# Deeper prefetch of the input rows in the first normalisation phase: three row buffers, relocated normalised tiles and a reordered start of the load queue

A Trainium2 kernel in raw Bass, reviewed for correctness before it was run.

## The reference

~~~python
import math
import jax, jax.numpy as jnp
from jax import lax
import numpy as np
D_MODEL = 1024
BATCH = 1
SEQ = 1024
DEPTH = 1
DEC_BATCH = 1
DEC_SEQ = 512
PAST_LEN = 128
N_META = 16
GRID_W = 64
HEAD_DIM = 64
NA_HEADS = 8
NA_WIDTH = NA_HEADS * HEAD_DIM
NA_MAX_KH = 8
NA_KW = 16
DIFF_HEADS = 4
DIFF_WIDTH = DIFF_HEADS * 2 * HEAD_DIM
MIX_WIDTH = NA_WIDTH + DIFF_WIDTH
PROJ_WIDTH = 3 * NA_WIDTH + 3 * DIFF_WIDTH
Q_BLOCK = 128
ROPE_THETA = 10000.0
N_EXPERTS = 16
EC_CAPACITY_FACTOR = 2
D_FF_EXPERT = 2048
RMS_EPS = 1e-6
SUBLN_EPS = 1e-5
kernel_name = 'hymba_na_diffattn_ec_encoder'
def _rmsnorm(x, g, eps=RMS_EPS):
    x32 = x.astype(jnp.float32)
    y = x32 * lax.rsqrt(jnp.mean(x32 * x32, axis=-1, keepdims=True) + eps)
    return (y * g.astype(jnp.float32)).astype(x.dtype)
def _rotary(t, cos, sin):
    half = t.shape[-1] // 2
    t32 = t.astype(jnp.float32)
    t1, t2 = t32[..., :half], t32[..., half:]
    c = cos[None, :, None, None, :]
    s = sin[None, :, None, None, :]
    return jnp.concatenate([t1 * c - t2 * s, t2 * c + t1 * s], axis=-1).astype(t.dtype)
def _neighbourhood_attention(q, k, v, rpb, meta_bias):
    B, L, H, dh = q.shape
    n_real = L - N_META
    rows = n_real // GRID_W
    kh = min(NA_MAX_KH, rows)
    scale = dh ** -0.5
    qm, km, vm = q[:, :N_META], k[:, :N_META], v[:, :N_META]
    qg = q[:, N_META:].reshape(B, rows, GRID_W, H, dh)
    kg = k[:, N_META:].reshape(B, rows, GRID_W, H, dh)
    vg = v[:, N_META:].reshape(B, rows, GRID_W, H, dh)
    r_idx = jnp.arange(rows)
    row_start = jnp.clip(r_idx - kh // 2, 0, rows - kh)
    c_idx = jnp.arange(GRID_W)
    col_idx = jnp.clip(c_idx - NA_KW // 2, 0, GRID_W - NA_KW)[:, None] + jnp.arange(NA_KW)
    col_off = col_idx - c_idx[:, None] + NA_KW - 1
    mb = meta_bias.astype(jnp.float32)
    s_mm = jnp.einsum('bqhd,bkhd->bhqk', qm, km).astype(jnp.float32) * scale + mb[None, :, None, :]
    out_meta = jnp.einsum('bhqk,bkhd->bqhd', jax.nn.softmax(s_mm, axis=-1).astype(v.dtype), vm)
    def row_fn(args):
        qr, r, rs = args
        kr = lax.dynamic_slice_in_dim(kg, rs, kh, axis=1)[:, :, col_idx]
        vr = lax.dynamic_slice_in_dim(vg, rs, kh, axis=1)[:, :, col_idx]
        row_off = rs + jnp.arange(kh) - r + NA_MAX_KH - 1
        bias = rpb[:, row_off[:, None, None], col_off[None]]
        bias = bias.transpose(0, 2, 1, 3).reshape(H, GRID_W, kh * NA_KW).astype(jnp.float32)
        s_loc = jnp.einsum('bqhd,bkqjhd->bhqkj', qr, kr).reshape(B, H, GRID_W, kh * NA_KW)
        s_loc = s_loc.astype(jnp.float32) * scale + bias[None]
        s_met = jnp.einsum('bqhd,bmhd->bhqm', qr, km).astype(jnp.float32) * scale + mb[None, :, None, :]
        p = jax.nn.softmax(jnp.concatenate([s_loc, s_met], axis=-1), axis=-1).astype(v.dtype)
        p_loc = p[..., :kh * NA_KW].reshape(B, H, GRID_W, kh, NA_KW)
        p_met = p[..., kh * NA_KW:]
        return (jnp.einsum('bhqkj,bkqjhd->bqhd', p_loc, vr)
                + jnp.einsum('bhqm,bmhd->bqhd', p_met, vm))
    out = lax.map(row_fn, (qg.transpose(1, 0, 2, 3, 4), r_idx, row_start))
    out = out.transpose(1, 0, 2, 3, 4).reshape(B, n_real, H, dh)
    return jnp.concatenate([out_meta, out], axis=1).reshape(B, L, H * dh)
def _diff_attention(q, k, v, lam, lambda_init, subln):
    B, L, H, _, dh = q.shape
    scale = dh ** -0.5
    def attend(qb):
        s = jnp.einsum('bqhcd,bkhcd->bhcqk', qb, k).astype(jnp.float32) * scale
        p = jax.nn.softmax(s, axis=-1)
        a = (p[:, :, 0] - lam * p[:, :, 1]).astype(v.dtype)
        return jnp.einsum('bhqk,bkhe->bqhe', a, v)
    n_real = L - N_META
    nblk = n_real // Q_BLOCK
    out_meta = attend(q[:, :N_META])
    qb = q[:, N_META:].reshape(B, nblk, Q_BLOCK, H, 2, dh).transpose(1, 0, 2, 3, 4, 5)
    out_real = lax.map(attend, qb).transpose(1, 0, 2, 3, 4).reshape(B, n_real, H, 2 * dh)
    o = jnp.concatenate([out_meta, out_real], axis=1)
    o = _rmsnorm(o, subln, SUBLN_EPS) * (1.0 - lambda_init)
    return o.reshape(B, L, H * 2 * dh)
def _expert_choice_ffn(h, w_router, w_gate, w_up, w_down):
    B, L, D = h.shape
    n_tok = B * L
    hf = h.reshape(n_tok, D)
    affinity = jax.nn.softmax((hf @ w_router).astype(jnp.float32), axis=-1)
    cap = EC_CAPACITY_FACTOR * n_tok // N_EXPERTS
    gate, idx = lax.top_k(affinity.T, cap)
    xe = hf[idx]
    a = jnp.einsum('ecd,edf->ecf', xe, w_gate)
    b = jnp.einsum('ecd,edf->ecf', xe, w_up)
    ye = jnp.einsum('ecf,efd->ecd', jax.nn.silu(a) * b, w_down) * gate[..., None].astype(h.dtype)
    out = jnp.zeros_like(hf).at[idx.reshape(-1)].add(ye.reshape(-1, D))
    return out.reshape(B, L, D)
def _layer(x, layer_idx, cos, sin, norm_mix, w_in, na_rpb, na_meta_bias, lambda_q1, lambda_k1,
           lambda_q2, lambda_k2, diff_subln, w_out, norm_ffn, w_router, w_gate, w_up, w_down):
    B, L, D = x.shape
    h = _rmsnorm(x, norm_mix)
    proj = h @ w_in
    splits = [NA_WIDTH, 2 * NA_WIDTH, 3 * NA_WIDTH, 3 * NA_WIDTH + DIFF_WIDTH, 3 * NA_WIDTH + 2 * DIFF_WIDTH]
    na_q, na_k, na_v, d_q, d_k, d_v = jnp.split(proj, splits, axis=-1)
    na_out = _neighbourhood_attention(na_q.reshape(B, L, NA_HEADS, HEAD_DIM),
                                      na_k.reshape(B, L, NA_HEADS, HEAD_DIM),
                                      na_v.reshape(B, L, NA_HEADS, HEAD_DIM),
                                      na_rpb, na_meta_bias)
    lambda_init = 0.8 - 0.6 * math.exp(-0.3 * layer_idx)
    lam = (jnp.exp(jnp.sum(lambda_q1.astype(jnp.float32) * lambda_k1.astype(jnp.float32)))
           - jnp.exp(jnp.sum(lambda_q2.astype(jnp.float32) * lambda_k2.astype(jnp.float32)))
           + lambda_init)
    dq = _rotary(d_q.reshape(B, L, DIFF_HEADS, 2, HEAD_DIM), cos, sin)
    dk = _rotary(d_k.reshape(B, L, DIFF_HEADS, 2, HEAD_DIM), cos, sin)
    dv = d_v.reshape(B, L, DIFF_HEADS, 2 * HEAD_DIM)
    diff_out = _diff_attention(dq, dk, dv, lam, lambda_init, diff_subln)
    x = x + jnp.concatenate([na_out, diff_out], axis=-1) @ w_out
    x = x + _expert_choice_ffn(_rmsnorm(x, norm_ffn), w_router, w_gate, w_up, w_down)
    return x
def _encode(x, meta_tokens, norm_mix, w_in, na_rpb, na_meta_bias, lambda_q1, lambda_k1, lambda_q2,
            lambda_k2, diff_subln, w_out, norm_ffn, w_router, w_gate, w_up, w_down, final_norm):
    B, T, D = x.shape
    L = N_META + T
    meta = jnp.broadcast_to(meta_tokens.astype(x.dtype)[None], (B, N_META, D))
    h = jnp.concatenate([meta, x], axis=1)
    pos = jnp.arange(L, dtype=jnp.float32)
    inv_freq = 1.0 / (ROPE_THETA ** (jnp.arange(0, HEAD_DIM, 2, dtype=jnp.float32) / HEAD_DIM))
    ang = pos[:, None] * inv_freq[None, :]
    cos, sin = jnp.cos(ang), jnp.sin(ang)
    for l in range(DEPTH):
        h = _layer(h, l, cos, sin, norm_mix[l], w_in[l], na_rpb[l], na_meta_bias[l], lambda_q1[l],
                   lambda_k1[l], lambda_q2[l], lambda_k2[l], diff_subln[l], w_out[l], norm_ffn[l],
                   w_router[l], w_gate[l], w_up[l], w_down[l])
    return _rmsnorm(h, final_norm)[:, N_META:]
def setup_inputs(seed: int = 0) -> dict:
    key = jax.random.key(seed)
    ks = jax.random.split(key, 20)
    f32 = jnp.float32
    nrm = lambda k, shape, s: jax.random.normal(k, shape, f32) * s
    return {
        'x_prompt': nrm(ks[0], (BATCH, SEQ, D_MODEL), 1.0),
        'x_sample': nrm(ks[1], (DEC_BATCH, DEC_SEQ, D_MODEL), 1.0),
        'meta_tokens': nrm(ks[2], (N_META, D_MODEL), 1.0),
        'norm_mix': 1.0 + nrm(ks[3], (DEPTH, D_MODEL), 0.01),
        'w_in': nrm(ks[4], (DEPTH, D_MODEL, PROJ_WIDTH), D_MODEL ** -0.5),
        'na_rpb': nrm(ks[5], (DEPTH, NA_HEADS, 2 * NA_MAX_KH - 1, 2 * NA_KW - 1), 0.02),
        'na_meta_bias': nrm(ks[6], (DEPTH, NA_HEADS, N_META), 0.02),
        'lambda_q1': nrm(ks[7], (DEPTH, HEAD_DIM), 0.1),
        'lambda_k1': nrm(ks[8], (DEPTH, HEAD_DIM), 0.1),
        'lambda_q2': nrm(ks[9], (DEPTH, HEAD_DIM), 0.1),
        'lambda_k2': nrm(ks[10], (DEPTH, HEAD_DIM), 0.1),
        'diff_subln': 1.0 + nrm(ks[11], (DEPTH, 2 * HEAD_DIM), 0.01),
        'w_out': nrm(ks[12], (DEPTH, MIX_WIDTH, D_MODEL), MIX_WIDTH ** -0.5),
        'norm_ffn': 1.0 + nrm(ks[13], (DEPTH, D_MODEL), 0.01),
        'w_router': nrm(ks[14], (DEPTH, D_MODEL, N_EXPERTS), D_MODEL ** -0.5),
        'w_gate': nrm(ks[15], (DEPTH, N_EXPERTS, D_MODEL, D_FF_EXPERT), D_MODEL ** -0.5),
        'w_up': nrm(ks[16], (DEPTH, N_EXPERTS, D_MODEL, D_FF_EXPERT), D_MODEL ** -0.5),
        'w_down': nrm(ks[17], (DEPTH, N_EXPERTS, D_FF_EXPERT, D_MODEL), D_FF_EXPERT ** -0.5),
        'final_norm': 1.0 + nrm(ks[18], (D_MODEL,), 0.01),
    }
def reference(x_prompt, x_sample, meta_tokens, norm_mix, w_in, na_rpb, na_meta_bias, lambda_q1,
              lambda_k1, lambda_q2, lambda_k2, diff_subln, w_out, norm_ffn, w_router, w_gate, w_up,
              w_down, final_norm):
    y_prompt = _encode(x_prompt, meta_tokens, norm_mix, w_in, na_rpb, na_meta_bias, lambda_q1,
                       lambda_k1, lambda_q2, lambda_k2, diff_subln, w_out, norm_ffn, w_router,
                       w_gate, w_up, w_down, final_norm)
    y_sample = _encode(x_sample, meta_tokens, norm_mix, w_in, na_rpb, na_meta_bias, lambda_q1,
                       lambda_k1, lambda_q2, lambda_k2, diff_subln, w_out, norm_ffn, w_router,
                       w_gate, w_up, w_down, final_norm)
    return (y_prompt, y_sample)
_drawn_inputs = setup_inputs
def setup_inputs(seed=0):
    import zlib
    import numpy as np
    out = dict(_drawn_inputs(seed))
    spreads = {}
    factors = {'norm_mix': 4.65,
     'na_rpb': 8.0,
     'na_meta_bias': 8.0,
     'lambda_k1': 14.103,
     'lambda_q2': 5.126,
     'lambda_k2': 8.0,
     'diff_subln': 6.807,
     'norm_ffn': 4.663,
     'final_norm': 33.461,
     'lambda_q1': 4.076}
    for name, (base, spread) in spreads.items():
        noise = np.random.default_rng([zlib.crc32(name.encode()), seed]).standard_normal(out[name].shape)
        drawn = base * np.exp(spread * noise) if base else spread * noise
        out[name] = __import__('jax').numpy.asarray(drawn.astype(out[name].dtype))
    for name, factor in factors.items():
        out[name] = (out[name] * factor).astype(out[name].dtype)
    return out
~~~

## The kernel before

This version passed the check below.

Parts that the change does not touch are left out, as marked.

~~~python
from contextlib import ExitStack
import numpy as np
import concourse.bass as bass
from concourse import mybir
f32 = mybir.dt.float32
f32r = mybir.dt.float32r
u32 = mybir.dt.uint32
ALU = mybir.AluOpType
ACT = mybir.ActivationFunctionType
AX = mybir.AxisListType
P = 128
D = 1024
KD = D // P
N_META = 16
GRID_W = 64
DH = 64
NA_HEADS = 8
N_PROMPT, N_SAMPLE = 1024, 512
N_REAL = N_PROMPT + N_SAMPLE
FULL = N_REAL // P
TAIL = 2 * N_META
NTOK = N_REAL + TAIL
NT = FULL + 1
PT = N_PROMPT // P
NA_W = 512
PROJ = 3072
UNITS = 4
N_EXP = 16
D_FF = 2048
CAP_P = 2 * (N_PROMPT + N_META) // N_EXP
CAP_S = 2 * (N_SAMPLE + N_META) // N_EXP
SLOTS = CAP_P + CAP_S
HS = SLOTS // 2
KH, KW = 8, 16
MASKED = -1e30
RMS_EPS, SUB_EPS = 1e-6, 1e-5
LAMBDA_INIT = 0.2
QCOLS = ((0, 384), (384, 768), (768, 1152), (1152, NTOK))
QMAX = NTOK - 1152
FCH = 256
NF = D_FF // P
PIECE = KD * FCH
GU = 2 * D_FF // FCH
PIECES = GU + KD
NRAW, NW = 4, 6
MIXR = 4
LEAD = 4
WIN, QW, QR = 32, 16, 8
WSTART = (0, 8, 24, 32)
KROWS = (12, 12, 8)
KCOLS = tuple(n * WIN for n in KROWS)
SLOT = sum(KCOLS) + 3 * N_META
BOFF = (0, KCOLS[0] + N_META, KCOLS[0] + KCOLS[1] + 2 * N_META)
PADR = 8
BROWS = 16
VCH = 24
SLOT_DMAS = 2 * 5 + 3
CREDIT = 1
PART = (N_PROMPT + N_META) // 2
LANES = 80
ROUNDS_P = -(-CAP_P // 8)
ROUNDS_S = -(-CAP_S // 8)
EARLY = ROUNDS_P - ROUNDS_S
def na_steps():
    out = []
    for ct, blocks in enumerate(((0,), (1, 2), (3,))):
        for block in blocks:
            for kind in range(3):
                out.append((ct, kind, block))
    return out + [(None, None, None)]
def diff_steps(last):
    prompt = [(t, P, P, 0, PT) for t in range(PT)]
    sample = [(t, P, P, PT, FULL - PT) for t in range(PT, FULL)]
    tails = [(FULL, TAIL, TAIL, PT, FULL - PT), (FULL, TAIL, N_META, 0, PT)]
    return tails + (prompt + sample if last else sample + prompt)
class Chain:
    def __init__(self, sem):
        self.sem, self.base, self.n, self.total = sem, 0, 0, 0
    def enter(self, i, per):
        self.per, self.base, self.n = per, self.total + i * per, 0
    def leave(self, turns):
        assert self.n == self.per, (self.n, self.per)
        self.total += turns * self.per
        self.base, self.n = self.total, 0
    def mark(self, ins):
        ins.then_inc(self.sem, 1)
        self.n += 1
# ... lines 88 to 92 left out
def build(nc, x_all, w_in, w_out, w_router, w_gate, w_up, w_down, rpb, meta_bias, lambdas, vecs,
          final_norm, rope, ident_in, flip_in, pair_mask, y):
    acc_d = nc.dram_tensor("residual_rows", (NTOK, D), f32, kind="Internal").ap()
    mix_d = nc.dram_tensor("mixed_heads", (NTOK, D), f32, kind="Internal").ap()
    h_d = nc.dram_tensor("normed_rows", (NTOK, D), f32, kind="Internal").ap()
    ROFF = 2 * KH - 1
    COFF = 2 * KW - 1
    FROWS = PADR + NA_HEADS * ROFF + PADR
    full_h = nc.dram_tensor("bias_full", (3, QW, FROWS, WIN), f32, kind="Internal")
    band_h = nc.dram_tensor("bias_band", (3, QW, NA_HEADS, BROWS, WIN), f32, kind="Internal")
    ctx = ExitStack()
    with ctx:
# ... lines 105 to 119 left out
        R = Region(start)
        ident = R("ident", [P, P])
        vec = R("vec", [P, 3 * KD])
        lam_off = R.off
# ... lines 124 to 130 left out
        ms2 = R("ms2", [P, 2, 1])
        rstd = R("rstd", [P, 2, 1])
        nmax = R("nmax", [P, 2, 2])
        mx0 = R("mx0", [P, 2, 1])
        ssum = R("ssum", [P, 4, 2])
        rec = R("rec", [P, 4, 2])
        gate_cur = R("gate_cur", [HS, 2])
        pmask = R("pmask", [2 * N_META, P])
        sr = R("sr", [P, 2, 1])
        idxT = R("idxT", [HS, 2, N_EXP], u32)
# ... lines 141 to 146 left out
        R = Region(const_end)
# ... lines 148 to 159 left out
        qTs += [R("qT1", [P, NTOK])]
        kTs += [R("kT1", [P, NTOK])]
        mix = R("mix", [P, MIXR, P])
        after_mix = R.off
        vT = R("vT", [P, QMAX])
        cos_off = R.off
        cos = R("cos", [P, N_PROMPT + N_META])
        sin = R("sin", [P, N_PROMPT + N_META])
        after_sin = R.off
        swp = R("swp", [P, QMAX])
        kind_off = R.off
        v0 = R("v0", [P, NT, P])
        after_v0 = R.off
        v_na = R("v_na", [P, VCH, P])
        v_meta = R("v_meta", [2 * N_META, P])
        e_na = R("e_na", [P, 2 * (KCOLS[0] + N_META)])
        et_na = R("et_na", [P, 2, KCOLS[0]])
        et_meta = R("et_meta", [2 * N_META, P])
        after_na = R.off
        bias = R("bias", [P, 2, 2 * SLOT])
        mask_fill = at("mask_fill", [P, 1024], fill_off)
        R = Region(after_v0)
        vs = [v0, R("v1", [P, NT, P])]
        e_df = R("e_df", [P, 2, 2, N_PROMPT + N_META])
        et_df = R("et_df", [P, 2, 9 * P])
        nsm = R("nsm", [P, 2, NT * N_META])
        nmm = R("nmm", [P, 2, NT])
        R = Region(after_v0)
        xt = R("xt", [P, 2, D])
        xn = R("xn", [P, 2, D])
        assert R.off <= after_na
        R = Region(late_off)
        h_full = R("h_full", [P, 2, KD, P])
        assert R.off <= after_mix
        R = Region(cos_off)
        junk = R("junk", [P, 2, D])
        assert R.off <= after_sin
        R = Region(const_end)
        w_out_sb = R("w_out_sb", [P, KD, D])
        wo_hi = R("wo_hi", [P, KD, D], f32r)
        wo_lo = R("wo_lo", [P, KD, D], f32r)
        w_rt = R("w_rt", [P, KD, N_EXP])
        assert R.off <= after_h
        R = Region(after_w)
        mixs = R("mixs", [P, 2, D])
        assert R.off <= late_off
        R = Region(after_h)
        mixT_hi = R("mixT_hi", [P, 2, KD, P], f32r)
        mixT_lo = R("mixT_lo", [P, 2, KD, P], f32r)
        xr = R("xr", [P, 2, D])
        assert R.off <= after_w
        R = Region(late_off)
        x2 = R("x2", [P, 2, D])
        xn2 = R("xn2", [P, 2, D])
        h2T = R("h2T", [P, 2, KD, P])
        aff_all = R("aff_all", [N_EXP, NTOK])
        aff = R("aff", [LANES, N_SAMPLE + N_META])
        junk2 = R("junk2", [P, 2, D])
        lg_e = R("lg_e", [P, 2, N_EXP])
        lg_a = R("lg_a", [P, 2, N_EXP])
        top_v = R("top_v", [LANES, 8 * ROUNDS_P])
        top_i = R("top_i", [LANES, 8 * ROUNDS_P], u32)
# ... lines 222 to 229 left out
        R = Region(const_end)
        raw = R("raw", [P, NRAW, PIECE])
        w_hi = R("w_hi", [P, NW, PIECE], f32r)
        w_lo = R("w_lo", [P, NW, PIECE], f32r)
        xg = R("xg", [HS, 2, D])
        xe = R("xe", [P, KD, 2, SLOTS], f32r)
        hid = R("hid", [P, NF, 2, SLOTS], f32r)
        part = R("part", [P, 2, 2, SLOTS])
        gusum = R("gusum", [P, 2, 2, SLOTS])
        sil = R("sil", [P, 2, SLOTS])
        hf = R("hf", [P, 2, SLOTS])
        y_part = R("y_part", [P, 2, SLOTS])
        yT = R("yT", [P, KD, SLOTS])
        ye = R("ye", [HS, 2, D])
        R = Region(const_end)
        g_fin = R("g_fin", [P, D])
        xf = R("xf", [P, FULL, D])
        yo = R("yo", [P, FULL, D])
        ms_f = R("ms_f", [P, FULL, 1])
        rstd_f = R("rstd_f", [P, FULL, 1])
        ps = ctx.enter_context(nc.psum_tensor("ps", [P, 8 * 512], f32))
        BANK = 512
        def sem(name):
            return ctx.enter_context(nc.semaphore(name))
        dve_own, act_own = sem("dve_own"), sem("act_own")
        const_in = sem("const_in")
        consts_dve = sem("consts_dve")
        vm_ready = sem("vm_ready")
        lam_dot, lam_exp = sem("lam_dot"), sem("lam_exp")
        x_in = [sem(f"x_in{b}") for b in range(2)]
        ss_ready, ms_ready, rstd_ready = sem("ss_ready"), sem("ms_ready"), sem("rstd_ready")
        xn_ready, xT_ready, h_ready = sem("xn_ready"), sem("xT_ready"), sem("h_ready")
        h_scaled, h_hi_done = sem("h_scaled"), sem("h_hi_done")
        w_qkv_in, pj_ready = [sem(f"w_qkv_in{j}") for j in range(3)], sem("pj_ready")
        wq_hi_done, wq_lo_done = sem("wq_hi_done"), sem("wq_lo_done")
        pj_evac, vt_ready, v_evac = sem("pj_evac"), sem("vt_ready"), sem("v_evac")
        vw_in = [sem(f"vw_in{b}") for b in range(4)]
        mix_out = [sem(f"mix_out{b}") for b in range(MIXR)]
        fill_ready, fill_in, diag_in = sem("fill_ready"), sem("fill_in"), sem("diag_in")
        band_in, bias_clear, tables_in = sem("band_in"), sem("bias_clear"), sem("tables_in")
        pmask_in = sem("pmask_in")
        mask_ready, bias_in = sem("mask_ready"), [sem(f"bias_in{b}") for b in range(2)]
        na_s, na_sb, na_e, na_t = sem("na_s"), sem("na_sb"), sem("na_e"), sem("na_t")
        na_et_a, na_et_d, na_o, na_mix = sem("na_et_a"), sem("na_et_d"), sem("na_o"), sem("na_mix")
        swp_in, qk_rot = sem("swp_in"), sem("qk_rot")
        df_ms, df_msn = sem("df_ms"), sem("df_msn")
        df_s, df_m, df_e, df_c = sem("df_s"), sem("df_m"), sem("df_e"), sem("df_c")
        df_t, df_et_a, df_et_d = sem("df_t"), sem("df_et_a"), sem("df_et_d")
        df_o, df_mix, df_sq = sem("df_o"), sem("df_mix"), sem("df_sq")
        wo_hi_done, wo_lo_done, mixT_hi_done = sem("wo_hi_done"), sem("wo_lo_done"), sem("mixT_hi_done")
        w_out_in, sub_ms, sub_rstd = sem("w_out_in"), sem("sub_ms"), sem("sub_rstd")
        mixs_in = [sem(f"mixs_in{b}") for b in range(2)]
        mixs_d, mT_ready, mT_evac = sem("mixs_d"), sem("mT_ready"), sem("mT_evac")
        xr_in = [sem(f"xr_in{b}") for b in range(2)]
        o_ready, x2_ready = sem("o_ready"), sem("x2_ready")
        x2_out = [sem(f"x2_out{b}") for b in range(2)]
        xn2_out = [sem(f"xn2_out{b}") for b in range(2)]
        ss2_ready, ms2_ready, rstd2_ready = sem("ss2_ready"), sem("ms2_ready"), sem("rstd2_ready")
# ... lines 288 to 316 left out
        CHUNKS = [(which, c) for which in range(3) for c in range(4)]
        NCH = len(CHUNKS)
        NA = na_steps()
        DFS = [diff_steps(u == UNITS - 1) for u in range(UNITS)]
        NS, DS = len(NA), len(DFS[0])
        ITERS = 2 * UNITS
        OCOL = P
        ROPES = 8
# ... lines 325 to 345 left out
        def chunk_of(uu, n):
            return (n % 3, n // 3) if uu == 0 else (n // 4, n % 4)
        def x_rows(t):
            return TAIL if t == FULL else P
        def main_at(a):
# ... lines 351 to 353 left out
        def exps(a, w):
            mid = KCOLS[0] + N_META
            return (slice(mid - N_META - w, mid), slice(mid, mid + N_META + w))[a]
        def key_chunks(kind, block):
            groups = ((2, 1, 0), (3, 2, 1), (5, 4))[kind]
            return [4 * g + block for g in groups]
        def turned(row):
            return PT * 2 - 1 - row if row < PT * 2 else PT * 2 + FULL * 2 - 1 - row
        FILLS = [(h, n, min(P, np_ - n)) for h, np_ in ((full_h, 3 * QW * FROWS * WIN // 1024),
                                                        (band_h, 3 * QW * NA_HEADS * BROWS * WIN // 1024))
                 for n in range(0, np_, P)]
        DIAGS = 5
        first_of = [min(s for s, x in enumerate(NA) if x[0] == ct) for ct in range(3)] + [NS]
        PAIRS = FULL // 2
        def c_tile(T):
            return FULL if T == 0 else T - 1
        FIRST = 4
        def c_rows(T):
            return TAIL if T == 0 else P
        w_in_v = w_in.rearrange("(k p) n -> p k n", p=P)
        w_out_v = w_out.rearrange("(k p) n -> p k n", p=P)
        def bcast(handle, off, dims):
            row = int(np.prod(handle.shape[1:]))
            return bass.AP(tensor=handle, offset=off, ap=[[row, handle.shape[0]]] + dims)
        @block.sync
        def _(sp):
            for b in range(2):
                sp.sem_inc(xn2_out[b], CREDIT)
            sp.dma_start(ident[:, :], ident_in).then_inc(const_in, 16)
            sp.dma_start(vec[:, :], vecs).then_inc(const_in, 16)
            sp.dma_start(lam4[:, :, :], lambdas.partition_broadcast(P)).then_inc(const_in, 16)
            def load_x(t):
                b, rows = t % 2, x_rows(t)
                if t >= 2:
                    sp.wait_ge(xn_ready, t - 1 + CREDIT)
                sp.dma_start(xt[0:rows, b, :], x_all[t * P:t * P + rows, :]).then_inc(x_in[b], 16)
            for t in range(2):
                load_x(t)
            def load_w(uu, j):
                if uu == 1:
                    sp.wait_ge(pj_ready, NCH - 2 + j + CREDIT)
                elif uu > 1:
                    sp.wait_ge(pj_ready, NCH * (uu - 1) + 4 * (j + 1) + CREDIT)
                kind, u = uu // UNITS, uu % UNITS
                col = (3 * kind + order(uu)[j]) * NA_W + u * P
                sp.dma_start(wqkv[:, j, :, :], w_in_v[:, :, col:col + P]).then_inc(w_qkv_in[j], 16)
            load_w(0, 0)
            sp.dma_start(pmask[:, :], pair_mask).then_inc(pmask_in, 16)
            load_x(2)
            load_w(0, 1)
            load_x(3)
            load_w(0, 2)
            load_x(4)
            sp.wait_ge(fill_ready, 1)
            for h, n, rows in FILLS:
                dst = bass.AP(tensor=h, offset=n * 1024, ap=[[1024, rows], [1, 1024]])
                sp.dma_start(dst, mask_fill[0:rows, :]).then_inc(fill_in, 16)
            load_x(5)
            def diagonal(ct, c, n, k0, off):
                src = bass.AP(tensor=rpb.tensor, offset=PADR * COFF + off, ap=[[0, n], [COFF, NA_HEADS * ROFF], [1, KW]])
                dst = bass.AP(tensor=full_h, offset=((ct * QW + c) * FROWS + PADR) * WIN + k0,
                              ap=[[FROWS * WIN + 1, n], [WIN, NA_HEADS * ROFF], [1, KW]])
                sp.dma_start(dst, src).then_inc(diag_in, 16)
            def edge(ct, c, n, k0):
                row0 = PADR - (n - 1)
                rows = NA_HEADS * ROFF + n - 1
                src = bass.AP(tensor=rpb.tensor, offset=row0 * COFF + KW - 1 - c, ap=[[COFF - 1, n], [COFF, rows], [1, KW]])
                dst = bass.AP(tensor=full_h, offset=((ct * QW + c) * FROWS + row0) * WIN + k0,
                              ap=[[(FROWS + 1) * WIN, n], [WIN, rows], [1, KW]])
                sp.dma_start(dst, src).then_inc(diag_in, 16)
            half = KW // 2
            load_x(6)
            sp.wait_ge(fill_in, 16 * len(FILLS))
            edge(0, 0, half, 0)
            diagonal(0, half, QW - half, 0, half - 1)
            load_x(7)
            diagonal(1, 0, QW, 0, half - 1)
            load_x(8)
            diagonal(2, 0, half + 1, half, half - 1)
            edge(2, half + 1, QW - half - 1, KW)
            load_x(9)
            load_x(10)
            sp.wait_ge(diag_in, 16 * DIAGS)
            src = bass.AP(tensor=full_h, offset=(PADR + 4) * WIN,
# ... lines 438 to 440 left out
            sp.dma_start(dst, src).then_inc(band_in, 16)
            load_x(11)
            load_x(12)
            def load_bias(i):
                u, ct, b = i // 3, i % 3, i % 2
# ... lines 446 to 490 left out
            for i in range(2):
                load_bias(i)
            load_w(1, 0)
            for block in range(4):
                load_windows(0, block)
            for j in range(1, 3):
                load_w(1, j)
            sp.dma_start(cos[:, :], rope[0]).then_inc(tables_in, 16)
            sp.dma_start(sin[:, :], rope[1]).then_inc(tables_in, 16)
            for u in range(UNITS):
                for s in range(NS + 2):
                    if u == UNITS - 1 and 0 <= s - 1 < ROPES:
                        swap_halves(0, s - 1)
                    if s in (4, 8, 12):
                        load_w(u + 2, s // 4 - 1)
                    if u < UNITS - 1:
                        for block in {7: (0, 1), 10: (2,), 13: (3,)}.get(s, ()):
# ... lines 508 to 530 left out
            def load_residual(T):
                b, rows, row = T % 2, c_rows(T), c_tile(T) * P
                if T >= 2:
                    sp.wait_ge(x2_ready, T - 1)
                sp.dma_start(xr[0:rows, b, :], x_all[row:row + rows, :]).then_inc(xr_in[b], 16)
            for u in range(UNITS):
                if u == UNITS - 1:
# ... lines 538 to 540 left out
                for s in range(DS + 3):
                    if u < UNITS - 1 and 0 <= s - 1 < ROPES:
                        swap_halves(u + 1, s - 1)
                    if u < UNITS - 2 and s in (4, 8, 12):
                        load_w(UNITS + u + 2, s // 4 - 1)
                    if 1 <= s - 2 < DS:
                        t, rows = DFS[u][s - 2][:2]
# ... lines 548 to 581 left out
                        c = n - GU
                        src = w_down[one, :, c * P:(c + 1) * P].rearrange("o (m p) n -> p (o m) n", p=P)
                        dst = raw[:, n % NRAW, :].rearrange("p (m n) -> p m n", n=P)
                    sp.dma_start(dst, src).then_inc(raw_in[n % NRAW], 16)
            load_expert(0, slice(0, 1), True)
            with sp.Fori(1, N_EXP) as e:
                load_expert(e, bass.ds(e, 1), False)
            sp.wait_ge(added, N_EXP + 1)
            sp.dma_start(g_fin[:, :], final_norm.partition_broadcast(P)).then_inc(g_in, 16)
            for n in range(FULL):
                sp.dma_start(xf[:, n, :], acc_d[n * P:(n + 1) * P, :]).then_inc(xf_in[n], 16)
            for n in range(FULL):
                sp.wait_ge(y3, n + 1)
                sp.dma_start(y[n * P:(n + 1) * P, :], yo[:, n, :]).then_inc(y_out, 16)
            sp.wait_ge(y_out, 16 * FULL)
        @block.scalar
        def _(act):
            own = Chain(act_own)
            def copy(out, in_, scale=1.0):
                return act.activation(out, in_, ACT.Copy, scale=scale)
            for started in (df_sq, affT_evac):
                act.sem_inc(started, CREDIT)
            act.wait_ge(lam_dot, 2)
            act.activation(lam_e[:, :], lam_s[:, :], ACT.Exp).then_inc(lam_exp, 1)
            def squares(t):
                b, rows = t % 2, x_rows(t)
                if t >= 2:
                    act.wait_ge(rstd_ready, t - 1 + CREDIT)
                act.wait_ge(x_in[b], 16 * (t // 2) + 16)
                act.activation(junk[0:rows, b, :], xt[0:rows, b, :], ACT.Square,
                               scale=D ** -0.5, accum_out=ms[0:rows, b, :]).then_inc(ss_ready, 1)
            def h_part(t):
                b, rows = t % 2, x_rows(t)
                act.wait_ge(h_scaled, t + 1 + CREDIT)
                copy(hT_hi[:, :, t * P:t * P + rows], h_full[:, b, :, 0:rows]).then_inc(h_hi_done, 1)
            def split_wq(uu, j):
                act.wait_ge(w_qkv_in[j], 16 * (uu + 1))
                for h in range(2):
                    ks = slice(4 * h, 4 * h + 4)
                    copy(wq_hi[:, j, ks, :], wqkv[:, j, ks, :]).then_inc(wq_hi_done, 1)
            def evac(uu, n, bank):
                slot, c = chunk_of(uu, n)
                which = order(uu)[slot]
                c0, c1 = QCOLS[c]
                off = bank * BANK
                act.wait_ge(pj_ready, NCH * uu + n + 1 + CREDIT)
                if which == 2:
                    act.wait_ge(vt_ready, 4 * uu + c)
                    copy(vT[:, 0:c1 - c0], ps[:, off:off + c1 - c0]).then_inc(pj_evac, 1)
                elif which == 1 and uu < UNITS:
                    for r in range(6 * c, 6 * c + 6):
                        at_k = turned(r) * GRID_W
                        ins = copy(kTs[uu % 2][:, at_k:at_k + GRID_W],
                                   ps[:, off + (r - 6 * c) * GRID_W:off + (r - 6 * c + 1) * GRID_W])
                    if c == 3:
                        ins = copy(kTs[uu % 2][:, N_REAL:NTOK], ps[:, off + N_REAL - c0:off + NTOK - c0])
                    ins.then_inc(pj_evac, 1)
                elif which == 1:
# ... lines 640 to 703 left out
            for u in range(UNITS):
                last = u == UNITS - 1
                for s in range(DS + 3 + last):
# ... lines 707 to 715 left out
                    if 0 <= n < DS:
# ... lines 717 to 719 left out
                        apart(act)
                        act.activation(e_sq[0:keep, n % 2, :], mix[0:keep, df_store(u, n) % MIXR, :], ACT.Square,
                                       accum_out=ms_d[0:keep, t, u:u + 1]).then_inc(df_sq, 1)
                    if s < DS:
# ... lines 724 to 759 left out
            def squares2(T):
                b, rows = T % 2, c_rows(T)
                act.wait_ge(x2_ready, T + 1)
                if T >= 2:
                    act.wait_ge(rstd2_ready, T - 1)
                act.activation(junk2[0:rows, b, :], x2[0:rows, b, :], ACT.Square,
                               scale=D ** -0.5, accum_out=ms2[0:rows, b, :]).then_inc(ss2_ready, 1)
            def normed(T):
# ... lines 768 to 770 left out
                if T >= 1:
                    act.wait_ge(h2_ready, T - 1 + CREDIT)
                copy(xn2[0:rows, b, :], x2[0:rows, b, :], rstd[0:rows, b, :]).then_inc(xn2_ready, 1)
            mix_hi(0)
            mix_hi(1)
# ... lines 776 to 843 left out
            for n in range(FULL):
                act.wait_ge(xf_in[n], 16)
                act.activation(yo[:, n, :], xf[:, n, :], ACT.Square,
                               scale=D ** -0.5, accum_out=ms_f[:, n, :]).then_inc(ss3, 1)
        @block.vector
        def _(dve):
            own = Chain(dve_own)
            for started in (xn_ready, h_scaled, wq_lo_done, v_evac, na_sb, na_mix, df_et_d, df_mix, sum_done,
                            yT_done):
                dve.sem_inc(started, CREDIT)
            dve.sem_inc(lo_done, NRAW)
            dve.memset(half_neg[:, :], -0.5).then_inc(consts_dve, 1)
            dve.memset(mask_fill[:, :], MASKED).then_inc(fill_ready, 1)
            dve.memset(bias[:, :, :], MASKED).then_inc(bias_clear, 1)
            dve.wait_ge(const_in, 16 * 3)
            for n in range(2):
                dve.tensor_tensor_reduce(out=lam4[:, 2 * n, :], in0=lam4[:, 2 * n, :], in1=lam4[:, 2 * n + 1, :],
                                         scale=1.0, scalar=0.0, op0=ALU.mult, op1=ALU.add,
                                         accum_out=lam_s[:, n:n + 1]).then_inc(lam_dot, 1)
            dve.wait_ge(lam_exp, 1)
            own.mark(dve.tensor_tensor(neglam[:, :], lam_e[:, 1:2], lam_e[:, 0:1], ALU.subtract))
            own.settle(dve)
            own.mark(dve.tensor_scalar(neglam[:, :], neglam[:, :], -LAMBDA_INIT, None, ALU.add))
            own.flat()
            def a_norm(t):
                b, rows = t % 2, x_rows(t)
                dve.wait_ge(rstd_ready, t + 1 + CREDIT)
                if t >= 2:
                    dve.wait_ge(xT_ready, t - 1 + CREDIT)
                dve.tensor_scalar(xn[0:rows, b, :], xt[0:rows, b, :], rstd[0:rows, b, :], None,
                                  ALU.mult).then_inc(xn_ready, 1)
            def a_scale(t):
                b, rows = t % 2, x_rows(t)
                dve.wait_ge(xT_ready, t + 1 + CREDIT)
                if t >= 2:
                    dve.wait_ge(h_ready, t - 1)
                src = ps[:, 2 * b * BANK:(2 * b + 2) * BANK].rearrange("p (k r) -> p k r", r=P)
                dve.tensor_tensor(h_full[:, b, :, 0:rows], src[:, :, 0:rows],
                                  bcast(vec, 0, [[1, KD], [0, rows]]), ALU.mult).then_inc(h_scaled, 1)
            def h_rest(t):
                b, rows = t % 2, x_rows(t)
                dve.wait_ge(h_hi_done, t + 1)
                cols = slice(t * P, t * P + rows)
                dve.tensor_tensor(hT_lo[:, :, cols], h_full[:, b, :, 0:rows], hT_hi[:, :, cols].bitcast(f32),
                                  ALU.subtract).then_inc(h_ready, 1)
            def split_wq(uu, j):
                for h in range(2):
                    ks = slice(4 * h, 4 * h + 4)
                    dve.wait_ge(wq_hi_done, 6 * uu + 2 * j + h + 1)
                    dve.tensor_tensor(wq_lo[:, j, ks, :], wqkv[:, j, ks, :], wq_hi[:, j, ks, :].bitcast(f32),
                                      ALU.subtract).then_inc(wq_lo_done, 1)
            def evac_v(uu, j):
                dst = vs[(uu - UNITS) % 2] if uu >= UNITS else v0
                dve.wait_ge(vt_ready, 4 * uu + j + 1)
                if j == 0 and 0 < uu <= UNITS:
                    for block in range(4):
                        dve.wait_ge(vw_in[block], 64 * uu)
                src = ps[:, 5 * BANK:6 * BANK].rearrange("p (j n) -> p j n", n=P)
# ... lines 902 to 941 left out
            for t in range(NT + 2):
# ... lines 943 to 950 left out
                if t in (5, 8, 11):
                    evac_v(0, (t - 5) // 3)
            dve.wait_ge(pmask_in, 16)
            dve.memset(ms_d[:, :, :], 1.0)
            evac_v(0, 3)
            split_wq(1, 0)
            for u in range(UNITS):
                if u > 0:
                    dve.wait_ge(na_o, NS * u)
                dve.wait_ge(v_evac, 4 * (u + 1) + CREDIT)
                dve.tensor_tensor(v_meta[:, :], v0[0:TAIL, FULL, :], pmask[:, :], ALU.mult).then_inc(vm_ready, 1)
                for s in range(NS + 2):
                    n = s - 2 if u < UNITS - 1 else s - 10
# ... lines 964 to 1290 left out
                    dve.tensor_tensor(yT[:, d, :], ps[:, off:off + SLOTS], y_part[:, d % 2, :],
                                      ALU.add).then_inc(yT_done, 1)
                result_rows(e, 1)
            dve.sem_inc(sum_done, 1)
            dve.sem_inc(yT_done, 1)
            dve.sem_inc(ye_d, 1)
            for n in range(LEAD - 1):
                split_lo(0, n)
            xe_lo_part(0)
            for e in range(N_EXP):
                expert(e, e == N_EXP - 1)
            dve.wait_ge(g_in, 16)
            for n in range(FULL):
                dve.wait_ge(rstd3, n + 1)
                dve.scalar_tensor_tensor(out=yo[:, n, :], in0=xf[:, n, :], scalar=rstd_f[:, n, :], in1=g_fin[:, :],
                                         op0=ALU.mult, op1=ALU.mult).then_inc(y3, 1)
        @block.tensor
        def _(pe):
            for started in (xT_ready, pj_ready, h2_ready):
                pe.sem_inc(started, CREDIT)
            pe.wait_ge(const_in, 16 * 3)
            def a_tile(t):
                b, rows = t % 2, x_rows(t)
                pe.wait_ge(xn_ready, t + 1 + CREDIT)
                if t >= 2:
                    pe.wait_ge(h_scaled, t - 1 + CREDIT)
                for k in range(KD):
                    off = 2 * b * BANK + k * P
                    ins = pe.transpose(ps[:, off:off + rows], xn[0:rows, b, k * P:(k + 1) * P], ident[0:rows, 0:rows])
                ins.then_inc(xT_ready, 1)
            def project(uu, n, half, bank, banks):
                p, c = chunk_of(uu, n)
                c0, c1 = QCOLS[c]
                if half == 0:
                    pe.wait_ge(wq_lo_done, 6 * uu + 2 * p + 2 + CREDIT)
                    if n >= banks:
                        pe.wait_ge(pj_evac, NCH * uu + n - banks + 1)
                off = bank * BANK
                for k in range(4 * half, 4 * half + 4):
                    for j, (wt, x) in enumerate(((wq_hi, hT_hi), (wq_hi, hT_lo), (wq_lo, hT_hi))):
                        ins = pe.matmul(ps[:, off:off + c1 - c0], wt[:, p, k, :], x[:, k, c0:c1],
                                        start=(k == 0 and j == 0), stop=(k == KD - 1 and j == 2))
                if half == 1:
                    ins.then_inc(pj_ready, 1)
            def v_rows(uu, j):
                pe.wait_ge(pj_evac, 3 * j + 1 if uu == 0 else NCH * uu + 4 * order(uu).index(2) + j + 1)
                if j > 0:
                    pe.wait_ge(v_evac, 4 * uu + j + CREDIT)
                c0, c1 = QCOLS[j]
                for n in range(3):
                    ins = pe.transpose(ps[:, 5 * BANK + n * P:5 * BANK + n * P + P], vT[:, n * P:n * P + P], ident[:, :])
                if j == 3:
                    ins = pe.transpose(ps[0:TAIL, 5 * BANK + 3 * P:6 * BANK], vT[:, 3 * P:3 * P + TAIL], ident[:, :])
                ins.then_inc(vt_ready, 1)
            ets = [sum(1 for x in NA[:n + 1] if x[1] is not None) for n in range(NS)]
            per_a = ets[-1]
            for t in range(3):
# ... lines 1348 to 1359 left out
            for u in range(UNITS):
# ... lines 1361 to 1383 left out
                def transposed(n):
# ... lines 1385 to 1388 left out
                    if kind is None:
                        apart(pe)
                        pe.transpose(ps[0:2 * N_META, 3 * BANK:3 * BANK + TAIL], e_na[0:TAIL, both],
                                     ident[0:TAIL, 0:TAIL]).then_inc(na_t, 1)
                        return
                    w = KCOLS[kind]
                    for a in range(2):
                        first = (mid - N_META - w, mid + N_META)[a]
                        for j in range(w // P):
                            off = (4 + a) * BANK + j * P
                            pe.transpose(ps[:, off:off + P], e_na[:, first + j * P:first + (j + 1) * P], ident[:, :])
                    pe.transpose(ps[0:2 * N_META, 3 * BANK:3 * BANK + P], e_na[:, both], ident[:, :]).then_inc(na_t, 1)
                def weighted(n):
                    ct, kind, block = NA[n]
# ... lines 1403 to 1438 left out
            for u in range(UNITS):
# ... lines 1440 to 1455 left out
                def turned_weights(n):
# ... lines 1457 to 1467 left out
                    for j in range(kt):
                        pe.transpose(ps[:, 4 * BANK + j * P:4 * BANK + j * P + rows],
                                     e_df[0:rows, b, 0, j * P:(j + 1) * P], ident[0:rows, 0:rows])
                    if not last:
                        pe.wait_ge(df_mix, u * DS + n + CREDIT)
                    pe.transpose(ps[0:N_META, 6 * BANK:6 * BANK + rows],
                                 e_df[0:rows, b, 0, kt * P:kt * P + N_META], ident[0:rows, 0:rows]).then_inc(df_t, 1)
                def weighted_values(uu, n):
                    t, rows, keep, k0, kt = DFS[uu][n]
# ... lines 1477 to 1535 left out
            def heads_to_columns(T):
# ... lines 1537 to 1542 left out
                for k in range(KD):
                    ins = pe.transpose(ps[:, k * P:k * P + rows], mixs[0:rows, b, k * P:(k + 1) * P], ident[0:rows, 0:rows])
                ins.then_inc(mT_ready, 1)
            def project_out(T, n, half):
# ... lines 1547 to 1558 left out
            def h2_to_columns(T):
# ... lines 1560 to 1569 left out
                for k in range(KD):
                    off = rbank(T) * BANK + k * P
                    ins = pe.transpose(ps[:, off:off + rows], xn2[0:rows, b, k * P:(k + 1) * P], ident[0:rows, 0:rows])
                ins.then_inc(h2_ready, 1)
            def logits(T):
# ... lines 1575 to 1581 left out
            def affinities_to_columns(T):
# ... lines 1583 to 1587 left out
                pe.transpose(ps[0:N_EXP, off:off + rows], lg_a[0:rows, b, :],
                             ident[0:rows, 0:rows]).then_inc(affT_ready, 1)
            def quarter(T, q):
                project_out(T, q // 2, q % 2)
# ... lines 1592 to 1619 left out
            for hh, r0, m in ((0, rest, HS), (1, 0, rest)):
                for n in range(2):
                    off = BANK + (2 * hh + n) * N_EXP
                    pe.transpose(ps[0:m, off:off + N_EXP], rivals[:, n, r0:r0 + m], ident[0:N_EXP, 0:N_EXP])
            for hh in range(2):
                for n in range(2):
                    off = (2 * hh + n) * N_EXP
                    ins = pe.transpose(ps[0:HS, off:off + N_EXP], slots[:, n, hh * HS:(hh + 1) * HS], ident[0:N_EXP, 0:N_EXP])
            ins.then_inc(slotT_ready, 1)
            pe.wait_ge(rivals_done, 1)
# ... lines 1630 to 1634 left out
            def gathered_to_columns(turn):
                pe.wait_ge(gather_in, 32 * (turn + 1))
                for k in range(KD):
                    for hh in range(2):
                        off = (k // 2) * BANK + (k % 2) * SLOTS + hh * HS
                        ins = pe.transpose(ps[:, off:off + HS], xg[:, hh, k * P:(k + 1) * P], ident[0:HS, 0:HS])
                    if k % 2:
                        ins.then_inc(xgT_ready, 1)
# ... lines 1643 to 1678 left out
            def result_columns(e, d):
# ... lines 1680 to 1683 left out
                for hh in range(2):
                    off = (6 + hh) * BANK + (d % 4) * P
                    ins = pe.transpose(ps[0:HS, off:off + P], yT[:, d, hh * HS:(hh + 1) * HS], ident[:, :])
                if d % 4 == 3:
                    ins.then_inc(yt_ready, 1)
# ... lines 1689 to 1692 left out
        def _(pool):
# ... lines 1694 to 1697 left out
            def stats(i, bs, rows, ready, src, eps_in, done):
                for b in bs:
# ... lines 1700 to 1702 left out
                    pool.wait_ge(eps_in, 2 * i + b + 1)
                    rsqrt(rstd[0:rows, b, :], src[0:rows, b, :], half_neg[0:rows, 0:1]).then_inc(done, 1)
            with pool.Fori(0, PAIRS) as i:
                stats(i, (0, 1), P, ss_ready, ms, ms_ready, rstd_ready)
# ... lines 1707 to 1756 left out
_OUT = "y_dram"
def kernel(**inputs):
# ... lines 1759 to 1769 left out
    arrays = {
        "x_all": np.concatenate([a["x_prompt"][0], a["x_sample"][0], a["meta_tokens"], a["meta_tokens"]]),
        "w_in": a["w_in"][0],
        "w_out": a["w_out"][0],
# ... lines 1774 to 1784 left out
        "rope": rope,
        "ident": np.eye(P, dtype=np.float32),
        "flip": np.concatenate([np.eye(HS, dtype=np.float32)[::-1],
                                np.eye(HS, HS, CAP_P - 2 * HS, dtype=np.float32)[::-1]], axis=1),
        "pair_mask": np.kron(np.eye(2, dtype=np.float32), np.ones((N_META, DH), np.float32)),
    }
    arrays = {f"{n}_dram": np.ascontiguousarray(x) for n, x in arrays.items()}
    aps = [nc.dram_tensor(n, x.shape, mybir.dt.from_np(x.dtype), kind="ExternalInput").ap() for n, x in arrays.items()]
    out = nc.dram_tensor(_OUT, (N_REAL, D), f32, kind="ExternalOutput").ap()
# ... lines 1794 to 1798 left out
~~~

## The change

The change lets the sync engine run further ahead in the first phase. `xt` grows from two slots to three (`XB = 3`), so a row tile can be loaded while two earlier ones are still being normalised. The normalised tile is split into `xns[0]`, kept beside `xt`, and `xns[1]`, placed behind `h_full`, so the region's total size does not grow. The first row tile now goes out ahead of the constants, and the three first weight loads go out ahead of the pair mask and the fourth row tile.

~~~diff
--- before.py
+++ after.py
@@ -55,8 +55,9 @@
 BROWS = 16
 VCH = 24
 SLOT_DMAS = 2 * 5 + 3
 CREDIT = 1
+XB = 3
 PART = (N_PROMPT + N_META) // 2
 LANES = 80
 ROUNDS_P = -(-CAP_P // 8)
 ROUNDS_S = -(-CAP_S // 8)
@@ -184,13 +185,14 @@
         et_df = R("et_df", [P, 2, 9 * P])
         nsm = R("nsm", [P, 2, NT * N_META])
         nmm = R("nmm", [P, 2, NT])
         R = Region(after_v0)
-        xt = R("xt", [P, 2, D])
-        xn = R("xn", [P, 2, D])
+        xt = R("xt", [P, XB, D])
+        xns = [R("xn0", [P, D])]
         assert R.off <= after_na
         R = Region(late_off)
         h_full = R("h_full", [P, 2, KD, P])
+        xns += [R("xn1", [P, D])]
         assert R.off <= after_mix
         R = Region(cos_off)
         junk = R("junk", [P, 2, D])
         assert R.off <= after_sin
@@ -255,9 +257,9 @@
         const_in = sem("const_in")
         consts_dve = sem("consts_dve")
         vm_ready = sem("vm_ready")
         lam_dot, lam_exp = sem("lam_dot"), sem("lam_exp")
-        x_in = [sem(f"x_in{b}") for b in range(2)]
+        x_in = [sem(f"x_in{b}") for b in range(XB)]
         ss_ready, ms_ready, rstd_ready = sem("ss_ready"), sem("ms_ready"), sem("rstd_ready")
         xn_ready, xT_ready, h_ready = sem("xn_ready"), sem("xT_ready"), sem("h_ready")
         h_scaled, h_hi_done = sem("h_scaled"), sem("h_hi_done")
         w_qkv_in, pj_ready = [sem(f"w_qkv_in{j}") for j in range(3)], sem("pj_ready")
@@ -378,18 +380,18 @@
         @block.sync
         def _(sp):
             for b in range(2):
                 sp.sem_inc(xn2_out[b], CREDIT)
+            def load_x(t):
+                b, rows = t % XB, x_rows(t)
+                if t >= XB:
+                    sp.wait_ge(xn_ready, t - XB + 1 + CREDIT)
+                sp.dma_start(xt[0:rows, b, :], x_all[t * P:t * P + rows, :]).then_inc(x_in[b], 16)
+            load_x(0)
             sp.dma_start(ident[:, :], ident_in).then_inc(const_in, 16)
             sp.dma_start(vec[:, :], vecs).then_inc(const_in, 16)
             sp.dma_start(lam4[:, :, :], lambdas.partition_broadcast(P)).then_inc(const_in, 16)
-            def load_x(t):
-                b, rows = t % 2, x_rows(t)
-                if t >= 2:
-                    sp.wait_ge(xn_ready, t - 1 + CREDIT)
-                sp.dma_start(xt[0:rows, b, :], x_all[t * P:t * P + rows, :]).then_inc(x_in[b], 16)
-            for t in range(2):
-                load_x(t)
+            load_x(1)
             def load_w(uu, j):
                 if uu == 1:
                     sp.wait_ge(pj_ready, NCH - 2 + j + CREDIT)
                 elif uu > 1:
@@ -397,13 +399,13 @@
                 kind, u = uu // UNITS, uu % UNITS
                 col = (3 * kind + order(uu)[j]) * NA_W + u * P
                 sp.dma_start(wqkv[:, j, :, :], w_in_v[:, :, col:col + P]).then_inc(w_qkv_in[j], 16)
             load_w(0, 0)
-            sp.dma_start(pmask[:, :], pair_mask).then_inc(pmask_in, 16)
             load_x(2)
             load_w(0, 1)
+            load_w(0, 2)
+            sp.dma_start(pmask[:, :], pair_mask).then_inc(pmask_in, 16)
             load_x(3)
-            load_w(0, 2)
             load_x(4)
             sp.wait_ge(fill_ready, 1)
             for h, n, rows in FILLS:
                 dst = bass.AP(tensor=h, offset=n * 1024, ap=[[1024, rows], [1, 1024]])
@@ -606,10 +608,10 @@
             def squares(t):
                 b, rows = t % 2, x_rows(t)
                 if t >= 2:
                     act.wait_ge(rstd_ready, t - 1 + CREDIT)
-                act.wait_ge(x_in[b], 16 * (t // 2) + 16)
-                act.activation(junk[0:rows, b, :], xt[0:rows, b, :], ACT.Square,
+                act.wait_ge(x_in[t % XB], 16 * (t // XB) + 16)
+                act.activation(junk[0:rows, b, :], xt[0:rows, t % XB, :], ACT.Square,
                                scale=D ** -0.5, accum_out=ms[0:rows, b, :]).then_inc(ss_ready, 1)
             def h_part(t):
                 b, rows = t % 2, x_rows(t)
                 act.wait_ge(h_scaled, t + 1 + CREDIT)
@@ -869,9 +871,9 @@
                 b, rows = t % 2, x_rows(t)
                 dve.wait_ge(rstd_ready, t + 1 + CREDIT)
                 if t >= 2:
                     dve.wait_ge(xT_ready, t - 1 + CREDIT)
-                dve.tensor_scalar(xn[0:rows, b, :], xt[0:rows, b, :], rstd[0:rows, b, :], None,
+                dve.tensor_scalar(xns[b][0:rows, :], xt[0:rows, t % XB, :], rstd[0:rows, b, :], None,
                                   ALU.mult).then_inc(xn_ready, 1)
             def a_scale(t):
                 b, rows = t % 2, x_rows(t)
                 dve.wait_ge(xT_ready, t + 1 + CREDIT)
@@ -1315,9 +1317,9 @@
                 if t >= 2:
                     pe.wait_ge(h_scaled, t - 1 + CREDIT)
                 for k in range(KD):
                     off = 2 * b * BANK + k * P
-                    ins = pe.transpose(ps[:, off:off + rows], xn[0:rows, b, k * P:(k + 1) * P], ident[0:rows, 0:rows])
+                    ins = pe.transpose(ps[:, off:off + rows], xns[b][0:rows, k * P:(k + 1) * P], ident[0:rows, 0:rows])
                 ins.then_inc(xT_ready, 1)
             def project(uu, n, half, bank, banks):
                 p, c = chunk_of(uu, n)
                 c0, c1 = QCOLS[c]
~~~

## The check

The check is the build for the chip, then a run in the instruction-level simulator with its race detector on. The run must end, and the outputs must be finite and agree with the reference within bounds. The ways it can end:

A. it passes
B. a data race: two accesses to the same memory (SBUF, PSUM or DRAM) that nothing orders, a PSUM bank conflict among them
C. a semaphore race: a wait that different increments can meet, or an increment or clear that is not ordered with a wait and can change what the wait sees
D. deadlock or hang: instructions wait on each other for ever, whether the build finds the cycle, the simulator stops, or the run times out
E. NaN or inf turns up in an output or on the way
F. wrong values: finite, but they differ from the reference by more than the check allows
G. a read of memory that was never written or still holds another tile's data, or an access out of bounds
H. the build refuses the kernel: no space, an operand or instruction that the hardware rules do not allow, or a check of the builder such as low-precision accumulation
I. the chip stops the program with an error

## The review, before the run

**Space.** `xt` [P,3,D] plus `xn0` is 4096 words, the same as the old `xt` plus `xn`, so `R.off <= after_na` still holds. `h_full` (2048) plus `xn1` (1024) is 3072 words. If `late_off` is where `qT1` begins, `qT1`+`kT1`+`mix` is 3648 words, so the assert holds and `xn1` lies inside `kT1`.

**Later owners of the moved bytes.**
- `kT1` is first written by `evac(1, ...)`, behind `pj_ready` above `NCH`. PE reaches that after every `a_tile`. Safe.
- `v_na` covers exactly the three `xt` slots. SP issues its loads after `load_w(1, 0)`, which waits for ten projections. The tenth needs the tail tile's columns, so all row reads are over. Safe.
- `v_meta` and `e_na` now lie on `xn0`, last read by `a_tile(12)`. DVE passes `a_scale(12)` before writing there. Safe.
- `mask_fill` sits at `fill_off`, which is not shown. If it were in the `kT1` tail, `a_norm(1)` would overwrite it before the fill DMAs read it. The `after_mix` assert would not notice.

**`x_in` counts.** Tile t increments `x_in[t % 3]`, and ACT waits for `16 * (t // XB) + 16`. `load_x(t)` waits for `xn_ready` of t-3, which follows ACT's wait on the previous use. One DMA is in flight per semaphore. Safe.

**`xt` reuse.** `t - XB + 1 + CREDIT` means `a_norm(t-3)` is done, and `squares(t-3)` precedes it through `rstd_ready`. Safe.

**`xns` reuse.** `a_norm(t)` waits `xT_ready >= t - 1 + CREDIT`, so `a_tile(t-2)` is done. The shapes are right, and only tile 12 is short.

**`ms` and `junk`.** Both keep two slots, and `squares(t)` waits for `rstd_ready` of t-2. Safe.

**Queue order.** `load_x(3)` needs only `a_norm(0)`. No wait precedes what feeds it, so there is no cycle. `pmask` and the weights keep their own semaphores.

**`rstd`, the place of least trust.** It still has two slots. Pool writes it with `rsqrt(rstd[0:rows, b, :], ...)`, and DVE reads it in `a_norm`. In the visible code Pool waits on `eps_in`, and `stats` takes no consumer semaphore among its parameters. Nothing visible makes Pool wait for `xn_ready`.

The old protection came through the load. `load_x(t+2)` waited for `a_norm(t)`, so `squares(t+2)`, `ss_ready` and Pool's rewrite of slot t % 2 all followed that read. With `XB = 3`, `load_x(t+2)` waits only for `a_norm(t-1)`, and `load_x(2)` waits for nothing.

For tile 2, `squares(2)` needs `rstd_ready >= 1 + CREDIT`, meaning `rstd` of tile 0 has been produced but not consumed. It also needs `x_in[2] >= 16`. Pool may then write `rstd[:, 0]` while `a_norm(0)` has not been ordered before it.

Only ACT's program order could restore the edge. If `h_part(0)` precedes `squares(2)`, then `h_scaled` implies `a_norm(0)`, and the same pattern covers later tiles. If ACT runs `squares(t)` ahead of `h_part(t-2)`, or otherwise looks ahead, tile 2 has no such edge. Later tiles would then rest on `a_norm(t)` preceding `a_scale(t-1)` on DVE. That ACT loop is among the lines left out.

A third row slot pays most when `squares` runs ahead, which is the unsafe arrangement. A happens-before detector would report it even when timing is kind.

**Numerics.** No arithmetic changes.

A 0.43, B 0.48, C 0.01, D 0.02, E 0.01, F 0.02, G 0.01, H 0.02, I 0.00

Forecast: B

## The result

The version failed with a data race.

~~~text
RaceCondition: Single-core race (core 0)
WRITE(rstd_59) without proper synchronization with prior op READ(rstd_59) which is DVE instruction #10, but this WRITE is only synchronized with DVE instructions through #7.
Prior Instruction I-7063 : DVE TensorScalarPtr wait:S[rstd_ready]>=2 out=[dt.float32@xn0_101_set:[[1024, 128], [1, 1024]]] in=[dt.float32@xt_100_set:[[3072, 128], [1, 1024]], dt.float32@rstd_59_set:[[2, 128], [1, 1]]] op0=AluOpType.mult reverse0=False op1=AluOpType.bypass reverse1=False apply_transpose=False is_tensor_scalar_addr=False is_scalar_tensor_tensor=False is_tensor_tensor_scan=False negate_second_output=False  update:S[xn_ready]++1
Current Instruction I-33600 :  PL TensorTensor wait:S[ms_ready]>=R[Pool_tmp_33594] out=[dt.float32@rstd_59_set:[[2, 128], [1, 1]]] in=[dt.float32@ms_57_set:[[2, 128], [1, 1]], dt.float32@half_neg_56_set:[[4, 128], [1, 1]]] op=AluOpType.pow  update:S[rstd_ready]++1
~~~

## The repair

A later version passed the same check. Against the failing version:

~~~diff
--- before.py
+++ after.py
@@ -602,19 +602,19 @@
             def copy(out, in_, scale=1.0):
                 return act.activation(out, in_, ACT.Copy, scale=scale)
             for started in (df_sq, affT_evac):
                 act.sem_inc(started, CREDIT)
             act.wait_ge(lam_dot, 2)
             act.activation(lam_e[:, :], lam_s[:, :], ACT.Exp).then_inc(lam_exp, 1)
             def squares(t):
                 b, rows = t % 2, x_rows(t)
                 if t >= 2:
-                    act.wait_ge(rstd_ready, t - 1 + CREDIT)
+                    act.wait_ge(xn_ready, t - 1 + CREDIT)
                 act.wait_ge(x_in[t % XB], 16 * (t // XB) + 16)
                 act.activation(junk[0:rows, b, :], xt[0:rows, t % XB, :], ACT.Square,
                                scale=D ** -0.5, accum_out=ms[0:rows, b, :]).then_inc(ss_ready, 1)
             def h_part(t):
                 b, rows = t % 2, x_rows(t)
                 act.wait_ge(h_scaled, t + 1 + CREDIT)
                 copy(hT_hi[:, :, t * P:t * P + rows], h_full[:, b, :, 0:rows]).then_inc(h_hi_done, 1)
             def split_wq(uu, j):
                 act.wait_ge(w_qkv_in[j], 16 * (uu + 1))
~~~

## Why

**The fault.** `rstd` still has two slots, `rstd = R("rstd", [P, 2, 1])`, and tile t uses slot t % 2. Pool writes the slot with `rsqrt(rstd[0:rows, b, :], src[0:rows, b, :], half_neg[0:rows, 0:1]).then_inc(done, 1)`. DVE reads it in `a_norm`. No wait in the visible Pool code makes Pool hold off until DVE has read the old value.

Before the change the load supplied that order. `load_x(2)` waited for `xn_ready >= 2 - 1 + 1 = 2`, which is the credit plus `a_norm(0)`. `squares(2)` waited for that load, and Pool's write for tile 2 came after `squares(2)`. So the slot was rewritten only after `a_norm(0)` had read it.

With `XB = 3` the condition `if t >= XB:` leaves `load_x(2)` without a wait. For later tiles the wait `t - XB + 1 + CREDIT` covers only `a_norm(t-3)`.

**How the message comes about.** The prior instruction waits on `rstd_ready >= 2` and writes `xn0`. In `a_norm`, `t + 1 + CREDIT = 2` gives t = 0, so this is `a_norm(0)` reading slot 0.

The current instruction is Pool's power op in the first phase's loop. Its wait value is in a register, so the trip must be counted out. Tile 0's write is the one `a_norm(0)` waits for. Tile 4's write is ordered, because `load_x(4)` waits for `xn_ready >= 3`, which includes `a_norm(0)`. That leaves tile 2, trip 1 with b = 0.

1. Pool writes `rstd` for tile 0, and `rstd_ready` reaches 2.
2. That value releases `a_norm(0)` on DVE. It also satisfies `squares(2)` on ACT, which waits for `2 - 1 + 1 = 2`.
3. `x_in[2]` reaches 16 with no help from DVE.
4. `squares(2)` increments `ss_ready`, and Pool goes on to rewrite slot 0 for tile 2.

No step includes `a_norm(0)`, so Pool's write has no path from DVE #10. The DVE knowledge that Pool does have stops at #7. That spacing would fit the second lambda reduction, which ACT awaits through `lam_dot`, followed by two `neglam` ops and `a_norm(0)`. The bodies of `settle` and `flat` are not shown, so this identification is a fit only.

**The repair.** One line changes: `act.wait_ge(rstd_ready, t - 1 + CREDIT)` becomes `act.wait_ge(xn_ready, t - 1 + CREDIT)`. For t = 2 it waits for 2, so `a_norm(0)` has completed. In general `squares(t)` now follows `a_norm(t-2)`, and Pool's rewrite of slot t % 2 follows `squares(t)`.

Nothing is lost by dropping the old wait. `a_norm(t-2)` itself waits for `rstd_ready >= t - 1 + CREDIT`, the same threshold, so `ms` and `junk` keep their protection. The lost order is put back, so this is a cure and not a way to quiet the detector. The repaired version passed the check.

**Kept by the repair.** The third `xt` slot, the move of `xn` into `xns`, the per-slot `x_in` counts and the new order of the load queue all remain in the passing version.

**Not settled.** The message names one race. Whether tile 3 and later tiles also lacked the order depends on ACT's loop and on the body of DVE's, which are left out. No output values of the failing version are shown. The speed of either version is not shown.

## On a chip

The missing order is real on a chip: the Trainium skill page "Trainium Architecture — The Big Picture" says the engines run in parallel and synchronise only through semaphores, so Pool could replace tile 0's `rstd` before DVE reads it, and tile 0's rows would be scaled by tile 2's factor, finite and wrong. By the code, DVE is released at the same `rstd_ready` value as ACT, and Pool's write still has to follow a Square over 1024 columns. DVE would therefore usually win, and no chip run is shown.

## The review in hindsight

The forecast was right, and so was the place. The deciding step was to ask what the old load wait had protected besides `xt`: "The old protection came through the load." From there the review showed with numbers that `squares(2)` needs only `rstd_ready >= 1 + CREDIT` and a load with no wait, so `a_norm(0)` drops out of the chain. The tool named that very pair: `a_norm(0)` as the read and Pool's `rsqrt` as the write.

The review also named one thing that could have restored the order, `h_part(0)` ahead of `squares(2)` on ACT. Those lines are left out, which explains the near-even split between A and B. The run shows that no such edge reached Pool's write.

Of the lines it cleared, `xt` reuse, the `x_in` counts, the `xns` placement and the queue order stand unchanged in the version that passed. No real flaw in the reasoning shows up against the result, though the list of later owners of `xn0` leaves out the start of `et_na`.

## What to carry to other kernels

When one buffer of a pipeline is made deeper, list every smaller buffer along the same chain that kept its old depth, and find the wait that orders its last reader before its next writer. A wait on a load may have been guarding such a buffer at second hand, as it did `rstd` here, and loosening it to suit the deeper buffer can remove that second guard. A wait on the producer's semaphore (`rstd_ready`) says that a value exists, not that it has been read; for that, look for a wait ordered after the consumer's read, such as the one on `xn_ready` here.
